# A change to a kernel

A Trainium2 kernel in raw Bass. Each change is traced through the code before it is run; then its result is given, and at the end why.

## The inputs

From the reference program:

~~~python
D_MODEL = 1024
BATCH = 1
SEQ = 512
DEPTH = 1
DEC_BATCH = 8
DEC_SEQ = 1
PAST_LEN = 4096
PAGE_SIZE = 128
CHUNK = 128
A_HEADS = 8
A_HEAD_DIM = D_MODEL // A_HEADS
A_WIDTH = A_HEADS * A_HEAD_DIM
B_HEAD_DIM = 64
B_HEADS = D_MODEL // B_HEAD_DIM
B_WIDTH = B_HEADS * B_HEAD_DIM
W_LORA = 64
A_LORA = 64
G_LORA = 128
SHIFT_WIDTH = 3 * B_WIDTH + W_LORA + A_LORA + G_LORA
OFF_U = 0
OFF_V = A_WIDTH
OFF_SHIFT = 2 * A_WIDTH
OFF_GATE_A = OFF_SHIFT + SHIFT_WIDTH
OFF_GATE_B = OFF_GATE_A + D_MODEL
IN_COLS = OFF_GATE_B + D_MODEL
N_GROUPS = 4
EXPERTS_PER_GROUP = 8
N_EXPERTS = N_GROUPS * EXPERTS_PER_GROUP
TOP_K = 2
D_EXPERT = 256
RMS_EPS = 1e-6
LN_EPS = 1e-5
GN_EPS = 64e-5
kernel_name = 'hybrid_sgu_rwkv7_hmoe_step'
~~~

The reference program's inputs, by name, type and shape:

~~~text
x_prompt: float32 [1, 512, 1024]
x_sample: float32 [8, 1, 1024]
state_wkv: float32 [1, 8, 16, 64, 64]
state_shift: float32 [1, 8, 3328]
norm_mix_w: float32 [1, 1024]
w_in: float32 [1, 1024, 7424]
sgu_ln_w: float32 [1, 8, 128]
sgu_ln_b: float32 [1, 8, 128]
sgu_w_s: float32 [1, 8, 128, 128]
sgu_b: float32 [1, 8, 128]
rwkv_mu: float32 [1, 3328]
w_lora_up: float32 [1, 64, 1024]
w_bias: float32 [1, 1024]
a_lora_up: float32 [1, 64, 1024]
a_bias: float32 [1, 1024]
g_lora_up: float32 [1, 128, 1024]
k_k: float32 [1, 1024]
k_a: float32 [1, 1024]
r_k: float32 [1, 16, 64]
lnx_w: float32 [1, 16, 64]
lnx_b: float32 [1, 16, 64]
proj_a: float32 [1, 1024, 1024]
proj_b: float32 [1, 1024, 1024]
w_out: float32 [1, 1024, 1024]
norm_ffn_w: float32 [1, 1024]
router_group: float32 [1, 1024, 4]
router_group_bias: float32 [1, 4]
router_expert: float32 [1, 1024, 32]
router_expert_bias: float32 [1, 32]
moe_w_gate: float32 [1, 32, 1024, 256]
moe_w_up: float32 [1, 32, 1024, 256]
moe_w_down: float32 [1, 32, 256, 1024]
norm_final_w: float32 [1024]
~~~

## The kernel

This version passes the check below. Parts that the changes do not touch are left out, as marked.

~~~python
import math
from collections import namedtuple
from contextlib import ExitStack
import concourse.bass as bass
from concourse import mybir
F32 = mybir.dt.float32
I32 = mybir.dt.int32
ALU = mybir.AluOpType
ACT = mybir.ActivationFunctionType
AX = mybir.AxisListType
P = 128
D = 1024
NK = D // P
TP = 512
TS = 8
# ... lines 16 to 19 left out
NP = D // P
# ... lines 21 to 47 left out
GATES_AHEAD = [("gate", 0), ("gate", 1)] + [(kind, n + 2 * (kind == "gate")) for n in range(NP - 2) for kind in ("branch", "gate")] \
    + [("branch", NP - 2), ("branch", NP - 1)]
class Steps:
    def __init__(self, eng, sem, base=0):
        self.eng, self.sem, self.n, self.base = eng, sem, 0, base
# ... lines 53 to 67 left out
        step.did(eng.scalar_tensor_tensor(out=t, in0=t, scalar=-0.5, in1=x, op0=ALU.mult, op1=ALU.mult))
        step.wait()
        step.did(eng.scalar_tensor_tensor(out=y, in0=t, scalar=1.5, in1=y, op0=ALU.add, op1=ALU.mult))
# ... lines 71 to 92 left out
        step.did(eng.affine_select(out=view, in_=view, compare_op=op, fill=fill, base=base,
                                   pattern=pattern, channel_multiplier=cm))
# ... lines 95 to 129 left out
    step.did(eng.scalar_tensor_tensor(out=out, in0=diff[:, :], scalar=mu, in1=cols[:, 1:T + 1],
                                      op0=ALU.mult, op1=ALU.add))
# ... lines 132 to 147 left out
Blocks = namedtuple("Blocks", "b11 b12 b21 b22 t1 t2 t3 t4")
Rows = namedtuple("Rows", "a11 a12 a21 a22 s1 s2 s3 s4")
# ... lines 150 to 158 left out
def weight_sums(eng, w, sem, done):
    eng.tensor_tensor(w.t3, w.b22, w.b12, ALU.subtract).then_inc(sem, 1)
    eng.wait_ge(sem, done + 1)
    eng.tensor_tensor(w.t1, w.b12, w.b11, ALU.subtract).then_inc(sem, 1)
    eng.wait_ge(sem, done + 2)
    eng.tensor_tensor(w.t2, w.b22, w.t1, ALU.subtract).then_inc(sem, 1)
# ... lines 165 to 184 left out
def product(eng, bank, w, x, first=True, last=True):
    for k in range(NK // 2):
        ins = eng.matmul(bank[:, 0:TH], w[:, k, :], x[:, k, :], start=(first and k == 0), stop=(last and k == NK // 2 - 1),
                         skip_group_check=True)
    return ins
def w_cols(w_in, at):
    return w_in[0, :, at].rearrange("(k p) c -> p k c", p=P)
def phase_inputs(nc, m, a):
    ctx, sb, ps, sem = open_phase(nc)
    with ctx:
# ... lines 195 to 233 left out
        s_vec, s_sq, s_ms, s_rstd, s_scaled, s_xt, s_xe, s_zero, s_table, s_vt, s_ve, s_shift, s_ident, s_const = \
            (sem("t_" + n) for n in ("vec", "sq", "ms", "rstd", "scaled", "xt", "xe", "zero", "table", "vt", "ve", "shift",
# ... lines 236 to 249 left out
        def _(eng):
# ... lines 251 to 259 left out
            eng.tensor_tensor(x.s1, x.a21, x.a22, ALU.add).then_inc(s_row_sums, 1)
            eng.wait_ge(s_row_sums, 1)
            eng.tensor_tensor(x.s2, x.s1, x.a11, ALU.subtract).then_inc(s_row_sums, 1)
# ... lines 263 to 549 left out
def phase_chunks(nc, m, a):
    ctx, sb, ps, sem = open_phase(nc)
    with ctx:
# ... lines 553 to 606 left out
        def _(eng):
# ... lines 608 to 628 left out
            def turn_bk_v(c, g):
# ... lines 630 to 633 left out
                elif g == 1:
# ... lines 635 to 738 left out
            product(eng, m.psv[:, 0], first_v[:, 0:NK // 2, :], x.a11, last=False).then_inc(m.s_hp, 1)
            eng.wait_ge(s_t2, 2 * (NK // 2))
            product(eng, m.psv[:, 1], m.t2_first, x.s2, last=False).then_inc(m.s_hp, 1)
# ... lines 742 to 910 left out
            for h in range(2):
                load_uv(eng, m, a, h, h)
            eng.wait_ge(s_sh_e, 1)
            eng.dma_start(a["new_shift_prompt"][0, 0].rearrange("(c p) -> c p", p=P), sh[0:NSH, 0, :]).then_inc(s_out, 16)
            eng.dma_start(a["new_shift_sample"][0, 0:2].rearrange("t (c p) -> (t c) p", p=P), sh[NSH:3 * NSH, 0, :]).then_inc(s_out, 16)
            for n in range(1, 3):
                eng.dma_start(a["new_shift_sample"][0, 3 * n - 1:3 * n + 2].rearrange("t (c p) -> (t c) p", p=P), sh[:, n, :])\
                   .then_inc(s_out, 16)
            eng.wait_ge(s_sto, G)
            eng.dma_start(a["new_wkv_prompt"][0, 0].rearrange("(n e) i j -> i n e j", e=2),
                          sto[:, :, :].rearrange("i n (e j) -> i n e j", e=2)).then_inc(m.s_wkv, 16)
            eng.wait_ge(s_out, 64)
def phase_gating(nc, m, a):
    ctx, sb, ps, sem = open_phase(nc)
    with ctx:
        lnw = sb("uv_lnw", [P, D])
        lnb = sb("uv_lnb", [P, D])
        sbias = sb("uv_sb", [P, D])
        gv = sb("uv_gv", [P, 2, T])
        gu = sb("uv_gu", [P, 2, T])
        vn = sb("uv_vn", [P, NT, P])
        vns = sb("uv_vns", [TS, D])
        st = sb("uv_st", [P, NT + 1, 6])
        mv = sb("uv_mv", [P, NT + 1, 2])
        lnv = sb("uv_lnv", [P, NT + 1])
        rstd = sb("uv_rstd", [P, NT + 1])
        eps = sb("uv_eps", [P, 1])
        pause = sb("uv_pause", [P, 1])
        T1 = sb("uv_T1", [P, 2, 8, HD])
        dots = sb("uv_dots", [P, 2, HD])
        dot = sb("uv_dot", [P, 2])
        bank_x, bank_y = m.psv[:, 0], m.psv[:, 1]
        bank_w = ps("uv_psw3", [P, 512])
        pst = ps("uv_pst", [P, 512])
        psx = ps("uv_psx", [P, 512])
        psw = ps("uv_psw", [P, 512])
        pss = ps("uv_pss", [P, 512])
        kept = ps("uv_kept", [P, 512])
        (s_row, s_bias, s_xf, s_gv, s_gu, s_t, s_t1, s_sum, s_mv, s_ln, s_rs, s_vn, s_sp, s_ya, s_step, s_zero, s_eps, s_cv,
         s_ws, s_piece, s_pool) = \
            (sem("u_" + n) for n in ("row", "bias", "xf", "gv", "gu", "t", "t1", "sum", "mv", "ln", "rs", "vn", "sp", "ya", "step",
                                     "zero", "eps", "cv", "ws", "piece", "pool"))
        r, wd, k, v, aa, b = (m.sv[:, n, :] for n in range(6))
        aa_kept, wr_kept = kept[:, 0:HD], kept[:, HD:2 * HD]
        part = lambda j: slice(8 * j, 8 * j + 8)
        over_i = lambda x: x.unsqueeze(1).to_broadcast([P, 8, HD])
        early, late = slice(0, TH), slice(TH, T)
        x = row_blocks(m.xT, m.xS)
        blocks = lambda h: head_blocks(m, h) if h < NP else set_blocks(m, h - NP)
        tile_a = lambda h: gv[:, h % 2, :] if h < NP else m.g[:, 0, 0, :]
        tile_b = lambda h: gu[:, h % 2, :] if h < NP else m.g[:, 0, 1, :]
        block = ctx.enter_context(nc.Block())
        row = lambda ap: ap.rearrange("l h d -> l (h d)").partition_broadcast(P).rearrange("p l d -> p (l d)")
        @block.sync
        def _(eng):
            for t, src in ((lnw, a["sgu_ln_w"]), (lnb, a["sgu_ln_b"])):
                eng.dma_start(t[:, :], row(src)).then_inc(s_row, 16)
# ... lines 968 to 977 stand in the diff
                if 3 <= h < 3 + SETS:
                    load_set(eng, m, a, h - 3)
            eng.wait_ge(s_vn, NP)
            eng.dma_start(a["new_chunk_v_sample"].rearrange("l b t h d -> (l b t) (h d)"), vns[:, :]).then_inc(s_cv, 16)
            eng.wait_ge(s_cv, 16)
        @block.tensor
        def _(eng):
            def turn_v(h):
                eng.wait_ge(s_xf, h + 1)
                eng.wait_ge(s_gv, h + 1)
                if h:
                    eng.wait_ge(s_vn, h)
                for c in range(NT):
                    eng.transpose(pst[:, c * P:(c + 1) * P], gv[:, h % 2, c * P:(c + 1) * P], m.ident[:, :])
                eng.transpose(psx[0:TS, 0:P], gv[:, h % 2, TP:T], m.ident[:, :]).then_inc(s_t, 1)
            def spatial(h):
                eng.wait_ge(s_vn, h + 1)
                if h:
                    eng.wait_ge(s_ya, h)
                for c in range(NT):
                    eng.matmul(pss[:, c * P:(c + 1) * P], vn[:, c, :], m.wst[:, h, :], start=True, stop=True)
# ... lines 999 to 1004 stand in the diff
                    else:
                        eng.wait_ge(m.s_set[0], 16)
                    eng.wait_ge(s_xf, h)
                    product(eng, bank_x, w.b11, x.a11, last=False).then_inc(m.s_hp, 1)
                    turn_v(h - 1)
                    eng.wait_ge(s_ws, ws + 3)
                    eng.wait_ge(s_sum, sums - 1)
                    product(eng, bank_y, w.t2, x.s2, last=False).then_inc(m.s_hp, 1)
                eng.wait_ge(s_t1, h + 1)
                product(eng, bank_x, w.b21, x.a12, first=False).then_inc(m.s_hp, 1)
                if h == 0:
                    eng.wait_ge(s_ws, 1)
                eng.wait_ge(s_sum, sums + 1)
# ... lines 1018 to 1024 stand in the diff
                eng.wait_ge(s_sum, sums + 3)
                product(eng, bank_w, w.b22, x.s4, first=False).then_inc(m.s_hp, 1)
                if h:
                    spatial(h - 1)
            w = set_blocks(m, 1)
            eng.wait_ge(m.s_set[1], 16)
            eng.wait_ge(s_xf, NP + 1)
            product(eng, bank_x, w.b11, x.a11, last=False).then_inc(m.s_prod, 1)
            eng.wait_ge(s_ws, 2 + 4 * (NP + 1))
            eng.wait_ge(s_sum, 5 * NP + 4)
            product(eng, bank_y, w.t2, x.s2, last=False).then_inc(m.s_prod, 1)
        @block.gpsimd
        def _(eng):
            step = Steps(eng, s_pool)
            w = head_blocks(m, 0)
            eng.tensor_tensor(w.t3, w.t2, w.b11, ALU.subtract).then_inc(s_ws, 1)
            eng.tensor_tensor(w.t4, w.b21, w.t2, ALU.subtract).then_inc(s_ws, 1)
            for h in range(NP + 1):
                if h >= 2:
                    eng.wait_ge(s_piece, h - 1)
                    state_update(eng, m, step, h - 2)
                if h + 1 < NP:
                    eng.wait_ge(m.s_uv[(h + 1) % 2], (h + 1) // 2 * 32 + 32)
                else:
                    eng.wait_ge(m.s_set[h + 1 - NP], 16)
                    eng.wait_ge(m.s_hp, 7 * h)
                weight_sums(eng, blocks(h + 1), s_ws, 2 + 4 * h)
        @block.scalar
        def _(eng):
            def root(h):
                eng.wait_ge(s_eps, 1)
                eng.wait_ge(s_mv, h + 1)
                eng.activation(lnv[:, :], mv[:, :, 1], ACT.Ln, bias=eps[:, 0:1]).then_inc(s_ln, 1)
                eng.wait_ge(s_ln, h + 1)
                eng.activation(rstd[:, :], lnv[:, :], ACT.Exp, scale=-0.5).then_inc(s_rs, 1)
            for h in range(NP + 1):
                func = ACT.Gelu_apprx_tanh if h < NP else ACT.Sigmoid
                eng.wait_ge(m.s_hp, 7 * h + 1)
                if 2 <= h < NP:
                    eng.wait_ge(s_t, h - 1)
# ... lines 1065 to 1071 stand in the diff
                eng.wait_ge(s_sum, 5 * h + 5)
                eng.activation(tile_b(h), tile_b(h), func).then_inc(s_gu, 1)
        @block.vector
        def _(eng):
            step = Steps(eng, s_step)
            def do(ins):
                step.did(ins)
                step.wait()
            def state_begin():
                step.did(eng.tensor_copy(aa_kept, aa))
                step.did(eng.tensor_tensor(wr_kept, wd, r, ALU.mult))
                step.did(eng.tensor_tensor(dots[:, 0, :], b, r, ALU.mult))
                do(eng.tensor_tensor(dots[:, 1, :], k, r, ALU.mult))
                do(eng.tensor_reduce(dot[:, :], dots[:, :, :], AX.X, ALU.add))
            def state_products(j):
                old = m.S[:, part(j), :]
                step.did(eng.tensor_tensor(T1[:, 0], old, over_i(aa_kept), ALU.mult))
                step.did(eng.tensor_tensor(T1[:, 1], old, over_i(wr_kept), ALU.mult))
            def state_sums(j):
                step.wait()
                step.did(eng.tensor_reduce(m.sa[:, part(j)], T1[:, 0], AX.X, ALU.add))
                do(eng.tensor_reduce(m.ys[:, part(j)], T1[:, 1], AX.X, ALU.add))
                eng.sem_inc(s_piece, 1)
            def state_end():
                do(eng.scalar_tensor_tensor(out=m.ys[:, :], in0=m.sa[:, :], scalar=dot[:, 0:1], in1=m.ys[:, :],
                                            op0=ALU.mult, op1=ALU.add))
                do(eng.scalar_tensor_tensor(out=m.ys[:, :], in0=v, scalar=dot[:, 1:2], in1=m.ys[:, :],
                                            op0=ALU.mult, op1=ALU.add))
            def turned(c):
                return pst[:, c * P:(c + 1) * P] if c < NT else psx[0:TS, 0:P]
            def rows(c):
                return P if c < NT else TS
            def moments(h):
                eng.wait_ge(s_t, h + 1)
                for c in range(NT + 1):
                    step.did(eng.bn_stats(st[0:rows(c), c, :], turned(c)))
                step.wait()
                eng.memset(pause[:, :], 0.0)
                for c in range(NT + 1):
                    step.did(eng.bn_aggr(mv[0:rows(c), c, :], st[0:rows(c), c, :]))
                step.wait()
                eng.sem_inc(s_mv, 1)
            def centred(h):
                if h == 0:
                    eng.wait_ge(s_row, 32)
                for c in range(NT + 1):
                    step.did(eng.scalar_tensor_tensor(out=turned(c), in0=turned(c), scalar=mv[0:rows(c), c, 0:1],
                                                      in1=lnw[0:rows(c), h * P:(h + 1) * P], op0=ALU.subtract, op1=ALU.mult))
            def normed(h):
                eng.wait_ge(s_rs, h + 1)
                step.wait()
                for c in (NT, *range(NT)):
                    out = vn[:, c, :] if c < NT else vns[:, h * P:(h + 1) * P]
                    ins = eng.scalar_tensor_tensor(out=out, in0=turned(c), scalar=rstd[0:rows(c), c:c + 1],
                                                   in1=lnb[0:rows(c), h * P:(h + 1) * P], op0=ALU.mult, op1=ALU.add)
                ins.then_inc(s_vn, 1)
            def gated(h):
                hs = slice(h * P, (h + 1) * P)
                if h == 0:
                    eng.wait_ge(s_bias, 16)
                eng.wait_ge(s_sp, h + 1)
                step.did(eng.tensor_tensor(pss[:, :].rearrange("p (c t) -> p c t", t=P), pss[:, :].rearrange("p (c t) -> p c t", t=P),
                                           sbias[:, hs].unsqueeze(1).to_broadcast([P, NT, P]), ALU.add))
                step.did(eng.tensor_scalar(psw[:, 0:TS], psw[:, 0:TS], m.w00[:, h:h + 1],
                                           sbias[:, h * P:h * P + 1], ALU.mult, ALU.add))
                step.wait()
                eng.wait_ge(s_gu, h + 1)
                eng.tensor_tensor(m.ya[:, h, 0:TP], pss[:, :], gu[:, h % 2, 0:TP], ALU.mult)
                eng.tensor_tensor(m.ya[:, h, TP:T], psw[:, 0:TS], gu[:, h % 2, TP:T], ALU.mult).then_inc(s_ya, 1)
            def u2(h):
                eng.wait_ge(s_t1, h + 1)
# ... lines 1143 to 1149 stand in the diff
                eng.wait_ge(s_sum, 5 * h + 2)
                eng.tensor_tensor(tile_b(h)[:, late], bank_w[:, 0:TH], tile_b(h)[:, late], ALU.add).then_inc(s_sum, 1)
            def c21(h):
                eng.wait_ge(m.s_hp, 7 * h + 6)
                eng.tensor_tensor(tile_a(h)[:, late], bank_y[:, 0:TH], tile_a(h)[:, late], ALU.add).then_inc(s_sum, 1)
            def c12(h):
                eng.wait_ge(m.s_hp, 7 * h + 7)
                eng.wait_ge(s_sum, 5 * h + 1)
                eng.tensor_tensor(tile_b(h)[:, early], bank_w[:, 0:TH], tile_b(h)[:, early], ALU.add).then_inc(s_sum, 1)
            eng.memset(eps[:, :], LN_EPS).then_inc(s_eps, 1)
            eng.memset(mv[:, :, :], 1.0).then_inc(s_zero, 1)
            eng.wait_ge(s_zero, 1)
            for h in range(NP + 1):
                if h:
                    c12(h - 1)
                if h >= 2:
                    gated(h - 2)
                if h:
                    moments(h - 1)
                u2(h)
                if h:
# ... lines 1171 to 1185 stand in the diff
def load_set(eng, m, a, i):
    kind, pair = GATES_AHEAD[i]
    stage_b, proj = pair >= NP // 2, kind == "branch"
    src = (a["proj_b"] if stage_b else a["proj_a"]) if proj else a["w_in"]
    first = (0 if proj else OFF_GB if stage_b else OFF_GA) + pair % (NP // 2) * 2 * P
    eng.dma_start(m.w_set[:, i % SETS], w_cols(src, slice(first, first + 2 * P))).then_inc(m.s_set[i % SETS], 16)
def phase_merge(nc, m, a):
    ctx, sb, ps, sem = open_phase(nc)
    with ctx:
        og = sb("mg_og", [P, 3, T])
        ogs = sb("mg_ogs", [P, NP, TS])
        sq = sb("mg_sq", [P, TP])
        var = sb("mg_var", [P, 2, TP])
        g = m.g
        t = sb("mg_t", [P, 2, T])
        sqs = sb("mg_sqs", [P, NP, TS])
        vars_ = sb("mg_vars", [P, NP, TS])
        bank_x, bank_y = m.psv[:, 0], m.psv[:, 1]
        bank_w = ps("mg_w", [P, 512])
        psl = m.psA
        psn = [ps(f"mg_psn{n}", [P, 512]) for n in range(2)]
        psq = ps("mg_psq", [P, 512])
        turned, means, squares = psq[:, 0:HD], psq[:, HD:2 * HD], psq[:, 2 * HD:3 * HD]
        by_pair = lambda ap: ap.rearrange("p (n b) -> p n b", b=TS)
        (s_t1, s_sum, s_xg, s_xp, s_g, s_mul, s_mg, s_ws, s_m, s_yc, s_sq, s_v, s_var, s_l, s_og, s_ogs, s_ln, s_rs,
         s_yb, s_step, s_rows) = \
            (sem("m_" + n) for n in ("t1", "sum", "xg", "xp", "g", "mul", "mg", "ws", "m", "yc", "sq", "v", "var", "l",
                                     "og", "ogs", "ln", "rs", "yb", "step", "rows"))
        (s_yst, s_ysr, s_ms, s_ycs, s_sqs, s_vs, s_vars, s_lns, s_rss, s_ybs, s_cv, s_state) = \
            (sem("m_" + n) for n in ("yst", "ysr", "ms", "ycs", "sqs", "vs", "vars", "lns", "rss", "ybs", "cv", "state"))
        y_sample = m.r[:, :, TP:T]
        lo, hi = slice(0, HD), slice(HD, P)
        early, late = slice(0, TH), slice(TH, T)
        n_sets = 2 * NP
        gate_rows = row_blocks(m.xT, m.xS)
        as_sums = lambda flat: flat[:, 0:3 * NK // 2 * TH].rearrange("p (n k t) -> p n k t", n=3, t=TH)
        a_rows = row_blocks(m.ya, as_sums(m.w_lo))
        b_rows = row_blocks(m.r, as_sums(m.wide[1]))
        block = ctx.enter_context(nc.Block())
        def gate_at(i):
            return GATES_AHEAD[i][0] == "gate"
        def rows_of(i):
            kind, q = GATES_AHEAD[i]
            return gate_rows if kind == "gate" else a_rows if q < NP // 2 else b_rows
        def tiles_of(i):
            kind, q = GATES_AHEAD[i]
            if kind == "gate":
                return g[:, q % 3]
            return m.mg[:, 2 * q:2 * q + 2, :] if q < NP // 2 else g[:, (NP - 3) % 3] if q == NP - 1 else t
        def after(kind, i):
            return sum(k == kind for k, _ in GATES_AHEAD[1:i])
        @block.sync
        def _(eng):
            eng.dma_start(m.gf[:, :], a["norm_ffn_w"].partition_broadcast(P).rearrange("p l d -> p (l d)")).then_inc(m.s_rt, 16)
            for name, cols in (("group", slice(0, NG)), ("expert", slice(NG, NG + NE))):
                eng.dma_start(m.rt[:, :, cols], a["router_" + name][0].rearrange("(k p) c -> p k c", p=P)).then_inc(m.s_rt, 16)
                eng.dma_start(m.rb[:, cols], a[f"router_{name}_bias"].partition_broadcast(P).rearrange("p l d -> p (l d)"))\
                   .then_inc(m.s_rt, 16)
            for i in range(SETS, n_sets):
# ... lines 1245 to 1259 left out
        def _(eng):
# ... lines 1261 to 1289 left out
            for i in range(1, n_sets):
# ... lines 1291 to 1294 left out
                if i > 1:
                    eng.wait_ge(m.s_set[i % SETS], 16 * (i // SETS) + 16)
                    if gate_at(i - 1):
                        eng.wait_ge(s_xg, after("gate", i))
                    else:
                        eng.wait_ge(s_xp, after("branch", i))
                    product(eng, bank_x, w.b11, x.a11, last=False).then_inc(m.s_prod, 1)
                    eng.wait_ge(s_ws, ws + 3)
                    eng.wait_ge(s_sum, sums - 1)
                    if i == 2:
                        eng.wait_ge(s_rows, 2)
                    if i == NP + 2:
                        eng.wait_ge(s_rows, 6)
                    product(eng, bank_y, w.t2, x.s2, last=False).then_inc(m.s_prod, 1)
                if p < NP:
                    lora(p)
                if i == 2:
                    sample_turned()
                if i == 3:
                    sample_variance()
                eng.wait_ge(s_t1, i)
                product(eng, bank_x, w.b21, x.a12, first=False).then_inc(m.s_prod, 1)
                eng.wait_ge(s_sum, sums + 1)
                if i == 2:
                    eng.wait_ge(s_rows, 3)
                if i == NP + 2:
                    eng.wait_ge(s_rows, 7)
                product(eng, bank_y, w.t3, x.s3, first=False, last=False).then_inc(m.s_prod, 1)
                if p < NP:
                    variance(p)
                if i > 1:
                    eng.wait_ge(s_sum, sums)
                product(eng, bank_w, w.t1, x.s1, last=False).then_inc(m.s_prod, 1)
                if i == 2:
                    sample_mean()
                if i > 1:
                    eng.wait_ge(s_ws, ws + 4)
                eng.wait_ge(s_sum, sums + 2)
                product(eng, bank_y, w.t4, x.a22, first=False).then_inc(m.s_prod, 1)
                eng.wait_ge(s_sum, sums + 3)
                if i == 2:
                    eng.wait_ge(s_rows, 4)
                if i == NP + 2:
                    eng.wait_ge(s_rows, 8)
                product(eng, bank_w, w.b22, x.s4, first=False).then_inc(m.s_prod, 1)
            eng.wait_ge(m.s_w_out, 16)
            eng.wait_ge(s_og, NP)
            for h in range(2):
                for k in range(NK // 2):
                    last = eng.matmul(m.psA[:, h, :], m.mg[:, k, 0:P], m.w_out_lo[:, k, h * 512:(h + 1) * 512],
                                      start=(k == 0), stop=False, skip_group_check=True)
            last.then_inc(m.s_low0, 1)
        @block.scalar
        def _(eng):
            def inverse_root(p):
                eng.wait_ge(s_var, p + 1)
                eng.activation(var[:, p % 2, :], var[:, p % 2, :], ACT.Ln).then_inc(s_ln, 1)
                if p == 2:
                    eng.wait_ge(s_vars, 1)
                    eng.activation(vars_[:, :, :], vars_[:, :, :], ACT.Ln).then_inc(s_lns, 1)
                eng.wait_ge(s_ln, p + 1)
                eng.activation(var[:, p % 2, :], var[:, p % 2, :], ACT.Exp, scale=-0.5).then_inc(s_rs, 1)
                if p == 2:
                    eng.wait_ge(s_lns, 1)
                    eng.activation(vars_[:, :, :], vars_[:, :, :], ACT.Exp, scale=-0.5).then_inc(s_rss, 1)
            for i in range(1, n_sets):
                (kind, q), dst, p = GATES_AHEAD[i], tiles_of(i), i - 1
                eng.wait_ge(m.s_prod, 7 * i - 6)
                if kind == "gate" and q >= 3:
                    eng.wait_ge(s_mul, q - 2)
                if kind == "branch" and q > NP // 2:
                    eng.wait_ge(s_mg, q - NP // 2)
                eng.activation(dst[:, 0, late], bank_x[:, 0:TH], ACT.Copy).then_inc(s_t1, 1)
                if p < NP:
                    eng.wait_ge(s_yc, p + 1)
                    if p:
                        eng.wait_ge(s_v, p)
                    eng.activation(sq[:, :], m.r[:, p, 0:TP], ACT.Square).then_inc(s_sq, 1)
                if 1 <= p < NP:
                    inverse_root(p - 1)
                if p < NP:
                    eng.wait_ge(s_l, p + 1)
                    if p >= 3:
                        eng.wait_ge(s_yb, p - 2)
                    eng.activation(split(og[:, p % 3, :]), halves(psl), ACT.Copy).then_inc(s_og, 1)
                    eng.wait_ge(s_og, p + 1)
                    eng.activation(ogs[:, p, :], og[:, p % 3, TP:T], ACT.Copy).then_inc(s_ogs, 1)
                if p == NP - 1:
                    inverse_root(p)
                if p == 1:
                    eng.wait_ge(s_ycs, 1)
                    eng.activation(sqs[:, :, :], y_sample, ACT.Square).then_inc(s_sqs, 1)
                if kind == "gate":
                    eng.wait_ge(m.s_prod, 7 * i - 4)
                    eng.activation(dst[:, 0, early], bank_x[:, 0:TH], ACT.Sigmoid).then_inc(s_xg, 1)
                    eng.wait_ge(s_sum, 5 * i - 1)
                    eng.activation(dst[:, 0, late], dst[:, 0, late], ACT.Sigmoid).then_inc(s_g, 1)
                    eng.wait_ge(s_sum, 5 * i)
                    eng.activation(dst[:, 1, :], dst[:, 1, :], ACT.Sigmoid).then_inc(s_g, 1)
        @block.vector
        def _(eng):
            step = Steps(eng, s_step)
            def do(ins):
                step.did(ins)
                step.wait()
            def centred(p):
                y = m.r[:, p, 0:TP]
                eng.wait_ge(s_m, p + 1)
                eng.scalar_tensor_tensor(out=y, in0=psn[0][:, :], scalar=-1.0 / HD, in1=y, op0=ALU.mult, op1=ALU.add)\
                   .then_inc(s_yc, 1)
            def spread(p):
                eng.wait_ge(s_v, p + 1)
                if p >= 2:
                    eng.wait_ge(s_yb, p - 1)
                eng.tensor_scalar(var[:, p % 2, :], psn[1][:, :], HD * GN_EPS, None, ALU.add).then_inc(s_var, 1)
            def scaled(p):
                y = m.r[:, p, 0:TP]
                eng.wait_ge(s_rs, p + 1)
                step.did(eng.scalar_tensor_tensor(out=y, in0=y, scalar=math.sqrt(HD), in1=var[:, p % 2, :],
                                                  op0=ALU.mult, op1=ALU.mult))
            def with_bonus(p):
                y = m.r[:, p, 0:TP]
                step.wait()
                step.did(eng.scalar_tensor_tensor(out=y, in0=y, scalar=vec(m, "lnx_w")[:, p:p + 1], in1=m.bonus[:, p, 0:TP],
                                                  op0=ALU.mult, op1=ALU.add))
            def gated(p):
                y = m.r[:, p, 0:TP]
                eng.wait_ge(s_og, p + 1)
                step.wait()
                eng.scalar_tensor_tensor(out=y, in0=y, scalar=vec(m, "lnx_b")[:, p:p + 1], in1=og[:, p % 3, 0:TP],
                                         op0=ALU.add, op1=ALU.mult).then_inc(s_yb, 1)
# ... lines 1426 to 1435 left out
                eng.tensor_scalar(vars_[:, :, :], by_pair(squares), HD * GN_EPS, None, ALU.add).then_inc(s_vars, 1)
            def sample_normed():
                row = [P, NP, TS]
                eng.wait_ge(s_rss, 1)
                do(eng.scalar_tensor_tensor(out=y_sample, in0=y_sample, scalar=math.sqrt(HD), in1=vars_[:, :, :],
                                            op0=ALU.mult, op1=ALU.mult))
                do(eng.tensor_tensor(y_sample, y_sample, vec(m, "lnx_w").unsqueeze(2).to_broadcast(row), ALU.mult))
                do(eng.tensor_tensor(y_sample, y_sample, m.bonus[:, :, TP:T], ALU.add))
                do(eng.tensor_tensor(y_sample, y_sample, vec(m, "lnx_b").unsqueeze(2).to_broadcast(row), ALU.add))
            def sample_gated():
                eng.wait_ge(s_ogs, NP)
                do(eng.tensor_tensor(y_sample, y_sample, ogs[:, :, :], ALU.mult))
                eng.sem_inc(s_ybs, 1)
            def first_sum(x):
                eng.tensor_tensor(x.s1, x.a21, x.a22, ALU.add).then_inc(s_rows, 1)
            def second_sum(x, done):
                eng.wait_ge(s_rows, done + 1)
                eng.tensor_tensor(x.s2, x.s1, x.a11, ALU.subtract).then_inc(s_rows, 1)
            def third_sum(x, done):
                eng.wait_ge(s_rows, done + 2)
                eng.tensor_tensor(x.s3, x.a11, x.a21, ALU.subtract).then_inc(s_rows, 1)
            def fourth_sum(x, done):
                eng.wait_ge(s_rows, done + 2)
                eng.tensor_tensor(x.s4, x.a12, x.s2, ALU.subtract).then_inc(s_rows, 1)
            def u2(i):
                dst = tiles_of(i)
                eng.wait_ge(s_t1, i)
                eng.wait_ge(m.s_prod, 7 * i - 5)
                eng.tensor_tensor(dst[:, 1, early], bank_y[:, 0:TH], dst[:, 0, late], ALU.add).then_inc(s_sum, 1)
            def u3(i):
                dst = tiles_of(i)
                eng.wait_ge(m.s_prod, 7 * i - 3)
                eng.tensor_tensor(dst[:, 1, late], bank_y[:, 0:TH], dst[:, 0, late], ALU.add).then_inc(s_sum, 1)
            def c22(i):
                dst = tiles_of(i)
                eng.wait_ge(m.s_prod, 7 * i - 2)
                eng.wait_ge(s_sum, 5 * i - 3)
                eng.tensor_tensor(dst[:, 1, late], bank_w[:, 0:TH], dst[:, 1, late], ALU.add).then_inc(s_sum, 1)
            def c21(i):
                dst = tiles_of(i)
                eng.wait_ge(m.s_prod, 7 * i - 1)
                eng.tensor_tensor(dst[:, 0, late], bank_y[:, 0:TH], dst[:, 0, late], ALU.add).then_inc(s_sum, 1)
            def c12(i):
                dst = tiles_of(i)
                eng.wait_ge(m.s_prod, 7 * i)
                eng.wait_ge(s_sum, 5 * i - 4)
                eng.tensor_tensor(dst[:, 1, early], bank_w[:, 0:TH], dst[:, 1, early], ALU.add).then_inc(s_sum, 1)
            def c11(i):
                q, dst = GATES_AHEAD[i][1], tiles_of(i)
                eng.wait_ge(m.s_prod, 7 * i - 4)
                if q:
                    eng.wait_ge(s_xg, q)
                eng.tensor_tensor(dst[:, 0, early], bank_x[:, 0:TH], g[:, q % 3, 0, early], ALU.mult).then_inc(s_xp, 1)
            def weighted(i):
                q, dst = GATES_AHEAD[i][1], tiles_of(i)
                if q:
                    eng.wait_ge(s_g, 2 * q)
# ... lines 1493 to 1498 stand in the diff
                    eng.wait_ge(s_mul, q + 1)
                    at = 2 * (q - NP // 2)
                    eng.tensor_tensor(m.mg[:, at:at + 2, :], dst[:, :, :], m.mg[:, at:at + 2, :], ALU.add).then_inc(s_mg, 1)
            for i in range(1, n_sets):
                p = i - 1
                if p:
                    c12(i - 1)
                if p < NP:
                    centred(p)
                if p and not gate_at(i - 1):
# ... lines 1509 to 1520 stand in the diff
                    sample_rows()
# ... lines 1522 to 1536 stand in the diff
                    spread(p)
                if not gate_at(i):
                    c11(i)
# ... lines 1540 to 1545 stand in the diff
                    with_bonus(p - 1)
                c21(i)
                if p == 0:
                    fourth_sum(a_rows, 0)
                if 1 <= p < NP:
                    gated(p - 1)
                if p == 1:
# ... lines 1553 to 1558 stand in the diff
            state_update(eng, m, Steps(eng, s_state), NP - 1)
            for i in range(2, n_sets):
                eng.wait_ge(m.s_set[i % SETS], 16 * (i // SETS) + 16)
                if i > 2:
                    eng.wait_ge(m.s_prod, 7 * (i - 2))
                weight_sums(eng, set_blocks(m, i), s_ws, 4 * (i - 2))
def load_gate_up(eng, m, a, x, expert):
    for n, src in enumerate((a["moe_w_gate"], a["moe_w_up"])):
        eng.dma_start(m.wgu[x][:, n], src[0, bass.ds(expert, 1)].rearrange("a (p k) f -> p (a k) f", p=P))\
           .then_inc(m.s_gate_up[x], 16)
def load_down(eng, m, a, x, expert):
    eng.dma_start(m.wd[x][:, :, :], a["moe_w_down"][0, bass.ds(expert, 1)].rearrange("a (k p) c -> p (a k) c", p=P))\
       .then_inc(m.s_down[x], 16)
EMPTY = 1 << 14
PITCH = 1 << 10
def phase_tail(nc, m, a):
    ctx, sb, ps, sem = open_phase(nc)
    NTT = NT + 1
    NL = NG + NE
    with ctx:
        w_hi = m.w_hi
        x2w = sb("tl_x2", [P, NT, D])
        x2s = sb("tl_x2s", [P, D])
        xnT_all = sb("tl_xnT", [P, 2 * NK * P])
        xnTs = sb("tl_xnTs", [P, NK, TS])
        xn = sb("tl_xn", [P, NTT, D])
        ms = sb("tl_ms", [P, NTT])
        rstd = sb("tl_rstd", [P, NTT])
        half = sb("tl_half", [P, NTT])
        slot_rs = sb("ex_slot_rs", [P, NE + EXTRA])
        rs_now = sb("ex_rs_now", [P, 1])
        logits = sb("ro_logits", [P, NTT, NL])
        pr = sb("ro_pr", [P, NE])
        nth = sb("ro_nth", [P, EXTRA])
        val = sb("ro_val", [P, 2, NTT])
        pg = sb("ro_pg", [P, NTT])
        mx = sb("ro_mx", [P, 2])
        q4 = sb("ro_q4", [P, 2, NG])
        top = sb("ro_top", [P, 2, NTT])
        oh = sb("ro_oh", [P, 2, NTT, NE])
        member = sb("ro_member", [P, NTT, NE])
        rk = sb("ro_rk", [P, 2, NTT])
        gx = sb("ro_gx", [P, NTT, NG])
        need = sb("ro_need", [P, NE], I32)
        extra = sb("ro_extra", [P, NE])
        end = sb("ro_end", [P, NE])
        late = sb("ro_late", [P, NE])
        owner = sb("ro_owner", [P, EXTRA])
        lates = sb("ro_lates", [P, 2, NTT])
        rki = sb("ro_rki", [P, 2, NTT], I32)
        blk = sb("ro_blk", [P, 2, NTT], I32)
        spot = sb("ro_spot", [P, 2, NTT], I32)
        low = sb("ro_low", [P, 2, NTT])
        gidx = sb("ex_gidx", [P, NE // 2 + 1], I32)
        xidx = sb("ex_xidx", [P, EXTRA + 1], I32)
        sidx = sb("ex_sidx", [P, NE + EXTRA], I32)
        gidx_now = sb("ex_gidx_now", [P, 1], I32)
        sidx_now = sb("ex_sidx_now", [P, 1], I32)
# ... lines 1617 to 1661 left out
        (s_w, s_o, s_os, s_lo, s_x2, s_sq, s_ms, s_xn, s_t1, s_t2, s_ts, s_te, s_te2, s_tes, s_r, s_lg, s_rts, s_zero,
         s_step) = (sem("o_" + n) for n in ("w", "o", "os", "lo", "x2", "sq", "ms", "xn", "t1", "t2", "ts", "te", "te2",
# ... lines 1664 to 2083 left out
        def _(eng):
# ... lines 2085 to 2090 left out
            def add(j):
                eng.wait_ge(s_x[j], 16)
                if j < NT:
                    eng.wait_ge(s_o, j + 1)
                    row = x2w[:, j, :].rearrange("p (h c) -> p h c", h=2)
                    eng.tensor_tensor(row, pso[j % 2][:, :, :], row, ALU.add).then_inc(s_x2, 1)
                else:
                    eng.wait_ge(s_os, 1)
                    for q in range(4):
                        row = x2s[0:TS, q * 256:(q + 1) * 256]
                        last = eng.tensor_tensor(row, psl[32 * q:32 * q + TS, 0:256], row, ALU.add)
# ... lines 2102 to 2218 left out
            def product(out, scale):
                eng.scalar_tensor_tensor(out=sg[:, out, :], in0=psg[out][:, P:2 * P], scalar=scale, in1=sg[:, out, :],
                                         op0=ALU.mult, op1=ALU.mult).then_inc(s_h, 1)
# ... lines 2222 to 2284 left out
            for k in range(NE):
                eng.wait_ge(s_sg, k + 1)
                product(k % 2, slot_rs[:, k:k + 1])
# ... lines 2288 to 2305 left out
            with eng.Fori(0, n) as q:
# ... lines 2307 to 2310 left out
                product(0, rs_now[:, 0:1])
# ... lines 2312 to 2318 left out
            def sum_up(j):
                n = size[j]
                dst = fx[:, j, :] if j < NT else fxs
                eng.wait_ge(s_fy[j], 16)
                for c in range(2):
                    y = fy[j // 2][:, j % 2, c, :] if j < NT else fys[0:TS, c, :]
                    last = eng.scalar_tensor_tensor(out=dst, in0=y, scalar=m.weight[0:n, c, at[j]:at[j] + 1], in1=dst,
# ... lines 2326 to 2329 left out
            def scaled(i, src, dst, gain):
                n = size[final[i]]
                eng.scalar_tensor_tensor(out=dst, in0=src, scalar=rstd[0:n, i:i + 1], in1=gain, op0=ALU.mult, op1=ALU.mult)\
                   .then_inc(s_fo, 1)
# ... lines 2334 to 2343 left out
            scaled(0, fxs, fxs, gf[0:TS, :])
            root(1, 3)
            sum_up(3)
            scaled(1, psA[:, :, :], by_half(fx[:, 0, :]), by_half(gf[:, :]))
            scaled(2, fx[:, 1, :], fx[:, 1, :], gf[:, :])
            root(3, 5)
            scaled(3, psT[:, :, :], by_half(fx[:, 2, :]), by_half(gf[:, :]))
            scaled(4, fx[:, 3, :], fx[:, 3, :], gf[:, :])
INPUTS = ('x_prompt', 'x_sample', 'state_wkv', 'state_shift', 'norm_mix_w', 'w_in', 'sgu_ln_w', 'sgu_ln_b', 'sgu_w_s',
          'sgu_b', 'rwkv_mu', 'w_lora_up', 'w_bias', 'a_lora_up', 'a_bias', 'g_lora_up', 'k_k', 'k_a', 'r_k', 'lnx_w',
# ... lines 2354 to 2360 left out
def build(nc, a):
# ... lines 2362 to 2364 left out
    m.d_tok = nc.dram_tensor("d_tok", (T, D), F32, kind="Internal").ap()
    m.d_x2 = nc.dram_tensor("d_x2", (T, D), F32, kind="Internal").ap()
    m.d_y2 = nc.dram_tensor("d_y2", (4 * PITCH, D // 2), F32, kind="Internal").ap()
# ... lines 2368 to 2371 left out
    with whole:
        m.s_set = [whole.enter_context(nc.semaphore(f"s_set{x}")) for x in range(SETS)]
        m.s_uv = [whole.enter_context(nc.semaphore(f"s_uv{x}")) for x in range(2)]
        m.s_S = whole.enter_context(nc.semaphore("s_S"))
        m.s_gl = whole.enter_context(nc.semaphore("s_gl"))
        m.s_hp = whole.enter_context(nc.semaphore("s_hp"))
# ... lines 2378 to 2396 left out
        with mixer:
# ... lines 2398 to 2437 left out
            merged, right = scope("right")
# ... lines 2439 to 2448 left out
        with late:
# ... lines 2450 to 2454 left out
            merged.close()
            across.close()
def kernel(**inputs):
# ... lines 2458 to 2462 left out
    for name in INPUTS:
        arrays[f"in_{name}"] = _np.ascontiguousarray(inputs[name])
        a[name] = nc.dram_tensor(f"in_{name}", arrays[f"in_{name}"].shape, F32, kind="ExternalInput").ap()
    for name, shape in OUTPUTS:
        a[name] = nc.dram_tensor(f"out_{name}", shape, F32, kind="ExternalOutput").ap()
# ... lines 2468 to 2470 left out
~~~

## The check

Each version is built for the chip and then run in the instruction-level simulator with its race detector on. The run must end, and the outputs must be finite and agree with the reference within bounds. A version can fail by a data race, a semaphore race, a deadlock, NaN or inf, wrong values, a read of memory that it has not written, or a refusal by the build. The simulator fills memory that was never written with NaN and refuses most reads of bytes that still belong to an earlier tile. The race detector takes semaphore waits and drains, with what follows from them, as order. Queue order serves between TensorE's matmuls and transposes, except in the row-tile case below; on another engine it does not order a compute instruction's write after an earlier compute instruction's read, whatever the distance. It also counts as data races, when nothing orders them, two engines on one PSUM bank and 32-partition quadrant, reads included; two matmuls from different row tiles of one tiling mode into one bank and quadrant; and two Pool instructions in which different Q7 cores both read or both write the same 16 partitions, the cores being counted from each operand's start partition. A wait on an engine's compute instruction covers its earlier compute instructions. Most reads of SBUF or PSUM bytes last written under another tensor's name are refused, padding included.

## Change 1, to the kernel above

~~~diff
--- before.py
+++ after.py
@@ -968,10 +968,11 @@
             for e in range(2):
                 eng.dma_start(m.S[HD * e:HD * (e + 1)],
                               a["state_wkv"][0].rearrange("b (n e) i j -> e (b n) i j", e=2)[e]).then_inc(m.s_S, 16)
-            eng.dma_start(sbias[:, :], row(a["sgu_b"])).then_inc(s_bias, 16)
             for h in range(2, NP):
                 eng.wait_ge(m.s_hp, 7 * (h - 1))
                 load_uv(eng, m, a, h % 2, h)
+                if h == 2:
+                    eng.dma_start(sbias[:, :], row(a["sgu_b"])).then_inc(s_bias, 16)
                 if h == 3:
                     eng.wait_ge(m.s_wkv, 16)
                     eng.dma_start(m.gl[:, :], a["g_lora_up"][0]).then_inc(m.s_gl, 16)
@@ -999,6 +1000,8 @@
                 eng.transpose(psw[:, 0:TS], vns[0:TS, h * P:(h + 1) * P], m.ident[0:TS, 0:TS]).then_inc(s_sp, 1)
             for h in range(NP + 1):
                 w, sums, ws = blocks(h), 5 * h, 4 * h - 2
+                if h == 0:
+                    product(eng, bank_w, w.t1, x.s1, last=False).then_inc(m.s_hp, 1)
                 if h:
                     if h < NP:
                         eng.wait_ge(m.s_uv[h % 2], (h // 2) * 32 + 32)
@@ -1018,7 +1021,7 @@
                 product(eng, bank_y, w.t3, x.s3, first=False, last=False).then_inc(m.s_hp, 1)
                 if h:
                     eng.wait_ge(s_sum, sums)
-                product(eng, bank_w, w.t1, x.s1, last=False).then_inc(m.s_hp, 1)
+                    product(eng, bank_w, w.t1, x.s1, last=False).then_inc(m.s_hp, 1)
                 eng.wait_ge(s_ws, ws + 4)
                 eng.wait_ge(s_sum, sums + 2)
                 product(eng, bank_y, w.t4, x.a22, first=False).then_inc(m.s_hp, 1)
@@ -1065,7 +1068,7 @@
                 eng.activation(tile_a(h)[:, late], bank_x[:, 0:TH], ACT.Copy).then_inc(s_t1, 1)
                 if h:
                     root(h - 1)
-                eng.wait_ge(m.s_hp, 7 * h + 3)
+                eng.wait_ge(m.s_hp, 7 * h + (3 if h else 4))
                 eng.activation(tile_a(h)[:, early], bank_x[:, 0:TH], func).then_inc(s_xf, 1)
                 eng.wait_ge(s_sum, 5 * h + 4)
                 eng.activation(tile_a(h)[:, late], tile_a(h)[:, late], func).then_inc(s_gv, 1)
@@ -1143,7 +1146,7 @@
                 eng.wait_ge(m.s_hp, 7 * h + 2)
                 eng.tensor_tensor(tile_b(h)[:, early], bank_y[:, 0:TH], tile_a(h)[:, late], ALU.add).then_inc(s_sum, 1)
             def u3(h):
-                eng.wait_ge(m.s_hp, 7 * h + 4)
+                eng.wait_ge(m.s_hp, 7 * h + (4 if h else 5))
                 eng.tensor_tensor(tile_b(h)[:, late], bank_y[:, 0:TH], tile_a(h)[:, late], ALU.add).then_inc(s_sum, 1)
             def c22(h):
                 eng.wait_ge(m.s_hp, 7 * h + 5)
@@ -1171,15 +1174,19 @@
                     centred(h - 1)
                     if h == 1:
                         state_begin()
-                        eng.wait_ge(m.s_S, 32)
-                    state_products(h - 1)
+                    else:
+                        state_products(h - 1)
                 u3(h)
                 if h:
                     normed(h - 1)
                 c22(h)
-                if h:
+                if h >= 2:
                     state_sums(h - 1)
                 c21(h)
+                if h == 1:
+                    eng.wait_ge(m.s_S, 32)
+                    state_products(0)
+                    state_sums(0)
             state_end()
             c12(NP)
             gated(NP - 1)
@@ -1493,6 +1500,8 @@
                 eng.wait_ge(s_sum, 5 * i)
                 step.did(eng.tensor_tensor(dst[:, 0, late], dst[:, 0, late], g[:, q % 3, 0, late], ALU.mult))
                 eng.tensor_tensor(dst[:, 1, :], dst[:, 1, :], g[:, q % 3, 1, :], ALU.mult).then_inc(s_mul, 1)
+            def merged(i):
+                q, dst = GATES_AHEAD[i][1], tiles_of(i)
                 if q >= NP // 2:
                     step.wait()
                     eng.wait_ge(s_xp, q + 1)
@@ -1509,12 +1518,11 @@
                     weighted(i - 1)
                 if p == 4:
                     sample_normed()
-                if p == NP:
-                    scaled(p - 1)
-                    sample_gated()
                 if p == NP + 1:
                     third_sum(b_rows, 4)
                 u2(i)
+                if p and not gate_at(i - 1):
+                    merged(i - 1)
                 if p == 0:
                     first_sum(a_rows)
                 if p == 1:
@@ -1522,15 +1530,16 @@
                 if p == 2:
                     sample_spread()
                 if p == NP:
+                    scaled(p - 1)
                     with_bonus(p - 1)
                     gated(p - 1)
-                    eng.wait_ge(s_yb, NP)
-                    first_sum(b_rows)
+                    sample_gated()
                 u3(i)
                 if p == 0:
                     second_sum(a_rows, 0)
                 if p == NP:
-                    second_sum(b_rows, 4)
+                    eng.wait_ge(s_yb, NP)
+                    first_sum(b_rows)
                 if 1 <= p < NP:
                     scaled(p - 1)
                 if p < NP:
@@ -1540,6 +1549,8 @@
                 if p == NP + 1:
                     fourth_sum(b_rows, 4)
                 c22(i)
+                if p == NP:
+                    second_sum(b_rows, 4)
                 if p == 0:
                     third_sum(a_rows, 0)
                 if 1 <= p < NP:
@@ -1553,6 +1564,7 @@
                     sample_centred()
             c12(n_sets - 1)
             weighted(n_sets - 1)
+            merged(n_sets - 1)
             step.wait()
         @block.gpsimd
         def _(eng):
~~~

### Trace

1. The diff, hunk by hunk.
 - Gating, sync: the `sbias` load (`s_bias`) moves behind `load_uv` of head 2.
 - Gating, tensor: for h = 0, `product(eng, bank_w, w.t1, x.s1, last=False)` moves to the head of the trip, and its old place goes under `if h:`.
 - Gating, scalar: the wait before the early gelu becomes `7 * h + (3 if h else 4)`.
 - Gating, vector: `u3` waits for 5 instead of 4 at h = 0.
 - Gating, vector: `state_products(0)`, `state_sums(0)` and the wait on `s_S` move behind `c21(1)`.
 - Merge, vector: `weighted` is split, and its add into `m.mg` (`s_mg`) becomes `merged`, called after `u2(i)` and once after the loop.
 - Merge, vector: at p = 8, `scaled`, `sample_gated`, `first_sum(b_rows)` and `second_sum(b_rows, 4)` each move later.

2. `sbias`. Sync at h = 2 waits `m.s_hp >= 7`, loads head 2, then issues the bias DMA. The reader is `gated(0)`, called in vector trip 2 behind `eng.wait_ge(s_bias, 16)`. Can value 7 depend on that trip? Its last product waits `s_sum >= 3`, which comes from `c22(0)` in trip 0. Nothing circular appears, and the full 16 is awaited before the read.

3. `s_hp` numbering at h = 0. Two products came from the chunk phase (bank_x, bank_y). The new order is 3 = bank_w t1, 4 = bank_x b21, 5 = bank_y t3, 6 = bank_y t4, 7 = bank_w b22. The scalar's gelu of bank_x waits 4, `u3` on bank_y waits 5, `c22` on bank_w waits 5 (above 3), `c21` waits 6, and `c12` waits 7. Each wait covers its product, and all increments come from one in-order engine. For h = 1 the order is as before: 8 to 14.

4. Are the operands of the early product ready? In this phase pool writes only `w.t3` and `w.t4` of head 0, while `t1` of head 0 has no writer in the block; the old wait of `s_ws >= 1` covered only t3. So `t1` and `x.s1` come from before this block; the t1 lines are left out. Bank_w is a bank of its own, `start` is on k = 0, and the Trainium skill says a `first_mm` clears only its own bank and quadrants. The scalar copy meanwhile reads bank_x, another bank. `c22(0)` reads bank_w after 5, and b22 waits `s_sum >= 3`. No conflict there.

5. State pieces. At h = 1 vector runs `state_begin()` (whose `do` waits), then u3, normed, c22, c21, then waits `s_S >= 32`, products(0) and sums(0). At h = 2 it runs products(1) and later sums(1); at h = 8, products(7) and sums(7). Parts 0 to 7 each occur once. T1 is rewritten at h = 2 after `do` of the last reduction waited, so the write after read is closed. Pool at h = 2 waits `s_piece >= 1`, given after c21(1), which needs `s_hp >= 13`. That needs `s_ws >= 6`, given by pool trip 0. No cycle arises.

6. Merge, trip p = 8 (i = 9). After u2(9): `scaled(7)`, `with_bonus(7)`, which begins with `step.wait()`, `gated(7)`, then `sample_gated()`, whose `do` waits. After u3: the wait `s_yb >= 8` and `first_sum` (`s_rows` 5). After c22: `second_sum` waits 5 and gives 6. Trip 10 gives third = 7 and fourth = 8. PE waits 6, 7 and 8 at i = 10. The order and the counts hold.

7. The split of `weighted`: what does `s_mg` gate? Scalar, before the first copy of a branch:
 `if kind == "branch" and q > NP // 2: eng.wait_ge(s_mg, q - NP // 2)`, then `eng.activation(dst[:, 0, late], bank_x[:, 0:TH], ACT.Copy).then_inc(s_t1, 1)`.
 `u2(i)` on vector begins with `eng.wait_ge(s_t1, i)`. Since scalar's loop starts at i = 1, `s_t1 = i` is reached only by scalar's trip i.

8. `GATES_AHEAD` with NP = 8 has 2 + 12 + 2 = 16 entries. Branch q sits at i = 2 + 2q for q = 0..5: branch 4 at i = 10, branch 5 at i = 12, gate 7 at i = 13. The last two are branch 6 at i = 14 and branch 7 at i = 15. So two branches are adjacent at the end.

9. Middle trip: scalar i = 12 (q = 5) waits `s_mg >= 1`. `merged(10)` runs in vector trip 11 after u2(11), which needs `s_t1 >= 11` from scalar trip 11, before the waiting instruction. This passes. Scalar i = 14 (q = 6) waits 2; `merged(12)` runs in trip 13 after u2(13), needing `s_t1 >= 13`. This passes too.

10. Last trip: scalar i = 15 (q = 7) waits `s_mg >= 3`. Merges so far are q = 4 and q = 5, giving 2. The third is `merged(14)`, called in vector trip 15 after `u2(15)`. `u2(15)` waits `s_t1 >= 15`, whose only fifteenth increment is the copy of scalar trip 15, standing behind the wait on `s_mg >= 3`. Is there another increment of either? `s_mg` is raised only in `merged`, and `s_t1` only by that copy. Before the change the add ran inside `weighted(14)`, ahead of `u2(15)`. Scalar and vector therefore wait on each other.

11. Would the data have been sound otherwise? `merged(14)` reads t while u2(15) writes `g[:, 2]`, so the tiles are disjoint. The call after the loop, `merged(15)`, waits `s_xp >= 8` and `s_mul >= 8`, both given by then. Only the wait order is at fault.

12. Weighing: the gating hunks close with waits in the printed lines, and the p = 8 moves do as well. The cycle at i = 15 depends on no timing: scalar needs `s_mg = 3`, and vector needs `s_t1 = 15` before it can give it. PE then stops at `s_t1 >= 15` also. The forecast is a hang near the end of the merge phase, on every schedule.

Verdict before the run: it deadlocks (chance of passing: 3 in 100).

### Result

The version deadlocked.

~~~text
DeadlockException: Deadlock detected!
simulate(): machine quiescent with 41 timeline(s) still parked — deadlock:
  core 0 I-8394: parked on SemWait { wait: SyncWait { sync_type: semaphore, id: 128, ant_name: Some("m_t1"), wait_mode: sem_ge_imm, wait_value: Some(15), wait_reg: None }, receive_overhead_ns: 29 }
  core 0 I-8608: parked on SemWait { wait: SyncWait { sync_type: semaphore, id: 134, ant_name: Some("m_mg"), wait_mode: sem_ge_imm, wait_value: Some(3), wait_reg: None }, receive_overhead_ns: 8 }
  core 0 I-8977: parked on SemWait { wait: SyncWait { sync_type: semaphore, id: 128, ant_name: Some("m_t1"), wait_mode: sem_ge_imm, wait_value: Some(15), wait_reg: None }, receive_overhead_ns: 11 }
[cut]
~~~

## Trying a fix

Step 10 holds. I-8608, m_mg at 3, is scalar's wait; I-8394 and I-8977, both m_t1 at 15, are `u2(15)` and PE, unassigned individually. Branch 7 fills `g[:, 2]`, whose last readers precede `merged(12)`. Count 2 therefore suffices, and `merged` stays after `u2`.

~~~diff
--- before.py
+++ after.py
@@ -1371,5 +1371,5 @@
                     eng.wait_ge(s_mul, q - 2)
                 if kind == "branch" and q > NP // 2:
-                    eng.wait_ge(s_mg, q - NP // 2)
+                    eng.wait_ge(s_mg, min(q, NP - 2) - NP // 2)
                 eng.activation(dst[:, 0, late], bank_x[:, 0:TH], ACT.Copy).then_inc(s_t1, 1)
                 if p < NP:
~~~

Branches 5, 6 and 7 now wait for counts 1, 2 and 2; `merged(12)` gives the second in trip 13. It follows `weighted(12)`, the last reader of `g[:, 2]`, so the copy and, through `s_t1`, `u2(15)` stay ordered. `merged(14)` reads `t`, a separate tile. The new risk is a race in the last trip or later that the hang hid, likely small since everything before that point already ran. Chance of passing: 88 in 100.

The patched version passed the check.

The run confirms that the hang is gone and that no further fault shows in this check; the patched version was not run on a chip. The patch cures the fault and gives up nothing: scalar already met count 2 at branch 6, so the last wait adds no order. Another place to mend is vector trip 15, with `merged(14)` called before `u2(15)`, at the price of that one deferral.

## Why change 1 failed

A wait whose only remaining increment lies behind that same wait never ends, whatever the timing. This follows from the code. Before the change the add stood inside `weighted(14)`, ahead of `u2(15)`, so the count arrived in time. A chip would hang too (not run); the Trainium skill's page "Debugging Trainium Hangs" lists unsatisfiable semaphore waits as a cause.

The trace in hindsight. The forecast of a deadlock was right. Step 10 decided it, on step 8's finding that branches 6 and 7 stand next to each other at i = 14 and i = 15.

Step 4 rested on left-out lines for the writers of head 0's `t1`. The patched version keeps that early product, and the check raised nothing against it. It also keeps the moved `sbias` load, the renumbered `s_hp` waits, the late state piece 0 and the p = 8 moves, which agrees with steps 2, 3, 5 and 6. Step 11's view that only the wait order was at fault fits the patch, which alters a single wait.

To carry over. When an instruction that signals another engine is moved behind a wait on that engine, list every wait on the signal and run the trips where the schedule's pattern breaks, here two adjacent branches at the end. Check that the increment that its new place waits for does not itself stand behind a wait for that same signal.
